# A change to a kernel

A Trainium2 kernel in raw Bass. Each change is traced through the code before it is run; then its result is given, and at the end why.

## The inputs

From the reference program:

~~~python
D_MODEL = 1024
BATCH = 1
SEQ = 256
DEPTH = 2
RMS_EPS = 1e-6
MIX_W = D_MODEL
A_HEADS = 4
A_HEAD_K = 128
A_HEAD_V = MIX_W // 2 // A_HEADS
A_KW = A_HEADS * A_HEAD_K
A_W = A_HEADS * A_HEAD_V
HGRN_CHUNK = 64
B_GROUPS = 4
B_W = MIX_W // 2
B_GROUP_DIM = B_W // B_GROUPS
GMLP_CHUNK = 128
EVEN_IN = 2 * A_KW + 2 * A_W + 2 * B_W
C_HEADS = 4
Q_LORA = 256
KV_LORA = 128
C_NOPE = 128
C_ROPE = 64
C_QK = C_NOPE + C_ROPE
C_V = MIX_W // 2 // C_HEADS
C_W = C_HEADS * C_V
ROPE_THETA = 10000.0
ATTN_Q_BLOCK = 128
D_HEADS = 4
D_HEAD_DIM = MIX_W // 2 // D_HEADS
D_W = D_HEADS * D_HEAD_DIM
MOBA_BLOCK = 256
MOBA_TOPK = 3
MOBA_Q_CHUNK = 64
ODD_IN = Q_LORA + KV_LORA + C_ROPE + 3 * D_W
PEER_HEADS = 8
PEER_N_KEYS = 128
PEER_N_EXPERTS = PEER_N_KEYS * PEER_N_KEYS
PEER_TOPK = 16
PEER_HALF = 128
PEER_QDIM = 2 * PEER_HALF
PEER_CHUNK = 128
GRID_W = 64
CTX_LEN = 256
N_MOD = 9
D_FF = 2816
A_HEADS_2 = 8
A_KV_HEADS = 2
A_HEAD_DIM = 64
WINDOW = 128
BLOCK = WINDOW
B_HEADS = 4
def setup_inputs(seed=0):
    out = dict(first_inputs(seed))
    for name, value in second_inputs(seed + 1).items():
        if name != "x":
            out[name + "_2"] = value
    return out
def setup_inputs(seed=0):
    import zlib
    import numpy as np
    out = dict(_drawn_inputs(seed))
    spreads = {}
    factors = {'l1_mla_cq_norm': 3.58,
     'l1_mla_q_norm': 3.876,
     'l1_mla_k_norm': 3.538,
     'l1_moba_q_norm': 4.386,
     'l1_moba_k_norm': 3.733,
     'b_mod_2': 5.022,
     'norm_g_2': 2.901,
     'w_a2_f_2': 3.355,
     'b_a_f_2': 8.0,
     'w_a2_b_2': 4.105,
     'b_a_b_2': 8.0,
     'sink_2': 64.0,
     'gla_g_2': 8.0,
     'pool_scale_2': 2.729}
    for name, (base, spread) in spreads.items():
        noise = np.random.default_rng([zlib.crc32(name.encode()), seed]).standard_normal(out[name].shape)
        drawn = base * np.exp(spread * noise) if base else spread * noise
        out[name] = jnp.asarray(drawn.astype(out[name].dtype))
    for name, factor in factors.items():
        out[name] = (out[name] * factor).astype(out[name].dtype)
    return out
~~~

## The kernel

This version passes the check below. Parts that the changes do not touch are left out, as marked.

~~~python
import math
from contextlib import ExitStack, contextmanager
import numpy as np
import concourse.bass as bass
from concourse import mybir
F32 = mybir.dt.float32
I32 = mybir.dt.int32
U32 = mybir.dt.uint32
F32R = mybir.dt.float32r
ALU = mybir.AluOpType
ACT = mybir.ActivationFunctionType
AX_X = mybir.AxisListType.X
P = 128
D = 1024
DC = D // P
T = 256
TT = T // P
EPS = 1e-6
NEG = -1.0e30
LOWEST = -3.0e38
PH, NK, PK = 8, 128, 16
# ... lines 22 to 29 stand in the diff
FT = FF // P
NMOD = 9
MT = NMOD * D // P
BC = 64
NBC = T // BC
WH, WD, WG = 8, 64, 2
COLS = [
    ("l0_norm_mix", 8), ("l0_hgrn_out_norm", 4), ("l0_norm_ffn", 8), ("l1_norm_mix", 8),
    ("l1_mla_cq_norm", 2), ("l1_mla_ckv_norm", 1), ("l1_norm_ffn", 8), ("c_2", 8), ("c_ctx_2", 8),
# ... lines 39 to 49 left out
ROW_AT, NROW = {}, 0
# ... lines 51 to 57 left out
def padded(nc, stack, name, shape, dt, to):
    tile = stack.enter_context(nc.sbuf_tensor(name, shape, dt))
    size = -(-math.prod(shape[1:]) * 4 // 32) * 32
    if size % to:
        stack.enter_context(nc.sbuf_tensor(f"{name}_pad", [P, (to - size % to) // 4], F32))
    return tile, -(-size // to) * to
def tile_in_lines(nc, stack, name, shape, dt=F32):
    return padded(nc, stack, name, shape, dt, LINE)[0]
def moving_tile(nc, stack, name, shape, dt=F32R):
# ... lines 67 to 70 left out
class Stage:
    def __init__(self, nc, ctx, name):
        self.nc, self.ctx, self.name, self.n_sems = nc, ctx, name, 0
    def sb(self, name, shape, dt=F32):
        return tile_in_lines(self.nc, self.ctx, f"{self.name}_{name}", shape, dt)
    def ps(self, name, shape):
        return self.ctx.enter_context(self.nc.psum_tensor(f"{self.name}_{name}", shape, F32))
    def sem(self, name):
        self.n_sems += 1
        return self.ctx.enter_context(
            self.nc.semaphore(f"{self.name}_{name}", STAGE_SEM + self.n_sems - 1))
# ... lines 82 to 84 left out
        st = Stage(nc, ctx, name)
# ... lines 86 to 89 left out
        self.eng, self.sem, self.n = eng, sem, 0
# ... lines 91 to 96 left out
def setup(nc, keep, dram, K):
    taken = 0
    def sb(name, shape, dt=F32):
        nonlocal taken
        tile, size = padded(nc, keep, name, shape, dt, 64)
        taken += size
        return tile
    K.x = sb("x_stream", [P, DC, T])
    K.xp = sb("x_normed", [P, 2, DC, T], F32R)
    K.cols = sb("cols", [P, NCOL])
    K.ones = sb("ones", [P, P])
    K.ident = sb("ident", [P, P])
    K.iota = sb("iota", [P, P])
    K.eps = sb("eps", [P, 1])
    K.lb = sb("lower_bound", [P, AH])
    K.nlb = sb("one_less_lower_bound", [P, AH])
    K.mod = [sb(f"mod{n}", [P, MT, 2 - n]) for n in range(2)]
    K.inv_freq = sb("inv_freq", [P, 32])
    K.cos, K.sin = sb("cos", [P, TT, 32]), sb("sin", [P, TT, 32])
    if (taken + MOVED) % LINE:
        sb("setup_end", [P, (LINE - (taken + MOVED) % LINE) // 4])
    K.col = lambda name: K.cols[:, COL_AT[name][0]:COL_AT[name][1]]
    K.row = lambda name: K.rows[:, ROW_AT[name][0]:ROW_AT[name][1]]
    with stage(nc, "setup") as st:
# ... lines 121 to 128 left out
        def _(sp):
            sp.dma_start(K.cols[:], dram["cols"]).then_inc(cols_in, 16)
            sp.dma_start(K.x[:], dram["x"]).then_inc(x_in, 16)
            at = ROW_AT["inv_freq"]
            sp.dma_start(K.inv_freq[:], dram["rows"][at[0]:at[1]].partition_broadcast(P)).then_inc(freq_in, 16)
# ... lines 134 to 136 left out
        def _(pool):
            pool.memset(K.ones[:], 1.0)
            pool.memset(K.eps[:], EPS)
            pool.memset(K.ident[:], 0.0).then_inc(cleared, 1)
# ... lines 141 to 143 left out
            pool.affine_select(out=K.ident[:], in_=K.ident[:], compare_op=ALU.not_equal, fill=1.0,
                               base=0, pattern=[[-1, P]], channel_multiplier=1).then_inc(filled, 1)
        @block.vector
        def _(dve):
# ... lines 148 to 152 left out
            dve.tensor_tensor(e[:], lg, mx2[:].unsqueeze(1).to_broadcast([P, 3, AH]),
                              ALU.subtract).then_inc(shifted, 1)
# ... lines 155 to 172 left out
class Norm:
    def __init__(self, st, K, tag, src, gain, shift=None, width=D, pair=None, raw=None, total=None):
        self.K, self.src, self.gain, self.shift, self.width = K, src, gain, shift, width
        self.pair, self.raw = pair, raw
# ... lines 177 to 181 left out
        self.sq = st.sb(f"{tag}_sq", [P, self.chunks, self.tokens])
# ... lines 183 to 186 left out
    def tensor(self, pe):
        for c in range(self.chunks):
            pe.wait_ge(self.squared_v if c % 2 else self.squared_a, c // 2 + 1)
            mm = pe.matmul(self.total, self.K.ones[:], self.sq[:, c], start=c == 0, stop=c == self.chunks - 1)
        mm.then_inc(self.summed, 1)
    def scalar_squares(self, act):
        for c in range(0, self.chunks, 2):
            act.activation(self.sq[:, c], self.src[:, c], ACT.Square).then_inc(self.squared_a, 1)
        act.activation(self.primed[:], self.K.eps[:], ACT.Sqrt)
    def vector_squares(self, dve):
        for c in range(1, self.chunks, 2):
            dve.tensor_tensor(self.sq[:, c], self.src[:, c], self.src[:, c], ALU.mult).then_inc(self.squared_v, 1)
    def scalar_root(self, act):
        act.wait_ge(self.summed, 1)
        act.activation(self.root[:], self.total, ACT.Sqrt, bias=self.K.eps[:], scale=1.0 / self.width)\
            .then_inc(self.rooted, 1)
# ... lines 203 to 206 left out
    def scalar_to(self, act, end):
        for c in range(self.scalar_at, end):
            act.wait_ge(self.scaled, c + 1)
            if self.shift is None:
                ins = cut_hi(act, self.pair[:, 0, c], self.sq[:, c])
            else:
                ins = act.activation(self.pair[:, 0, c], self.sq[:, c], ACT.Identity, bias=self.shift[:, c:c + 1])
                if c % 2:
                    ins = act.activation(self.sq[:, c], self.sq[:, c], ACT.Identity, bias=self.shift[:, c:c + 1])
            ins.then_inc(self.cut, 1)
        self.scalar_at = max(self.scalar_at, end)
    def vector_to(self, dve, end):
        for c in range(self.vector_at, end):
            for n in range(self.scaled_at, min(c + 3, self.chunks)):
                dve.scalar_tensor_tensor(out=self.sq[:, n], in0=self.src[:, n], scalar=self.gain[:, n:n + 1],
# ... lines 222 to 224 left out
            if self.pair is not None:
# ... lines 226 to 228 left out
                ins = dve.scalar_tensor_tensor(out=self.pair[:, 1, c], in0=self.sq[:, c], scalar=shift,
                                               in1=self.pair[:, 0, c].bitcast(F32), op0=ALU.add, op1=ALU.subtract)
            else:
                dve.wait_ge(self.scaled, c + 1)
                ins = dve.tensor_scalar(self.raw[:, c], self.sq[:, c], shift, None, ALU.add)
            ins.then_inc(self.done_v, 1)
        self.vector_at = max(self.vector_at, end)
    def gpsimd(self, pool):
        for c in range(1, self.chunks, 2):
            pool.wait_ge(self.cut, c + 1)
            cut_lo(pool, self.pair[:, 1, c], self.sq[:, c], self.pair[:, 0, c]).then_inc(self.done_p, 1)
    def wait_chunk(self, eng, c):
        eng.wait_ge(self.done_p if c % 2 else self.done_v, c // 2 + 1)
class HeadNorms:
    def __init__(self, st, K, sq, sums, out):
        self.K, self.sq, self.sums, self.out, self.n = K, sq, sums, out, sq.shape[1] // P
        self.summed, self.rooted, self.inverted, self.spread = (
# ... lines 246 to 255 stand in the diff
                           self.K.ident[:], start=True, stop=True)
        mm.then_inc(self.spread, 1)
    def scalar(self, act):
        act.wait_ge(self.summed, 1)
        act.activation(self.root[:], self.sums, ACT.Sqrt, bias=self.K.eps[:], scale=1.0 / P).then_inc(self.rooted, 1)
    def vector(self, dve):
        dve.wait_ge(self.rooted, 1)
        dve.reciprocal(self.rstd[:], self.root[:]).then_inc(self.inverted, 1)
class Cut:
    def __init__(self, st, tag, v, pair):
        self.v, self.pair, self.chunks = v, pair, v.shape[1]
        self.cut, self.done_v, self.done_p = (st.sem(f"{tag}_{x}") for x in ("cut", "done_v", "done_p"))
        self.scalar_at = self.vector_at = 0
    def tensor(self, pe):
        pass
# ... lines 271 to 274 left out
    def scalar_root(self, act):
        pass
    def vector_root(self, dve):
        pass
    def scalar_to(self, act, end):
        for c in range(self.scalar_at, end):
            cut_hi(act, self.pair[:, 0, c], self.v[:, c]).then_inc(self.cut, 1)
        self.scalar_at = max(self.scalar_at, end)
    def vector_to(self, dve, end):
        for c in range(self.vector_at, end):
            if c % 2 == 0:
                dve.wait_ge(self.cut, c + 1)
                cut_lo(dve, self.pair[:, 1, c], self.v[:, c], self.pair[:, 0, c]).then_inc(self.done_v, 1)
        self.vector_at = max(self.vector_at, end)
    def gpsimd(self, pool):
        for c in range(1, self.chunks, 2):
            pool.wait_ge(self.cut, c + 1)
            cut_lo(pool, self.pair[:, 1, c], self.v[:, c], self.pair[:, 0, c]).then_inc(self.done_p, 1)
# ... lines 293 to 298 left out
class Units:
# ... lines 300 to 308 left out
    def view(self, buf, n):
        b, c0, c1 = self.units[n]
        blk = self.blocks[b]
        k, size = blk.x.shape[0], (c1 - c0) * blk.width
# ... lines 313 to 325 left out
def project(nc, name, blocks, sources=lambda st: (), loads=(), ahead=None):
    raws, pairs = Units.RAWS, 3
    with stage(nc, name) as st:
        loaded = [st.sem(f"loaded{s}") for s in range(raws)]
        cut, ready, product, evacuated, hi_out = (
            st.sem(x) for x in ("cut", "ready", "product", "evacuated", "hi_out"))
# ... lines 332 to 341 left out
        def wait_ready(eng, n):
            if n == 0:
                eng.wait_ge(ready_0, 1)
            else:
                eng.wait_ge(ready, n)
        @block.sync
        def _(sp):
# ... lines 349 to 352 left out
            for n, (dst, source) in enumerate(loads):
                sp.dma_start(dst, source).then_inc(others, 16)
                sp.wait_ge(others, 16 * (n + 1))
        @block.tensor
        def _(pe):
# ... lines 358 to 360 left out
            for n, (b, c0, c1) in enumerate(units):
# ... lines 362 to 383 left out
                mm.then_inc(product, 1)
# ... lines 385 to 395 left out
        def _(act):
            def evacuate(b):
# ... lines 398 to 400 left out
                act.wait_ge(product, last_of[b] + 1)
# ... lines 402 to 411 left out
            for n in range(len(units)):
                if n >= stream.preloaded:
                    act.wait_ge(loaded[n % raws], 16 * (n // raws + (0 if stream.preloaded else 1)))
                if n >= pairs:
                    act.wait_ge(product, n - pairs + 1)
# ... lines 417 to 428 left out
        def _(dve):
            def evacuate(b):
                blk = blocks[b]
                if blk.form == "+":
                    dve.wait_ge(product, last_of[b] + 1)
# ... lines 434 to 446 left out
            for n in range(len(units)):
                if n:
                    dve.wait_ge(cut, n + 1)
                    cut_lo(dve, view(lo[:, n % pairs], n)[0], view(raw[:, n % raws], n)[0],
                           view(hi[:, n % pairs], n)[0]).then_inc(ready, 1)
# ... lines 452 to 458 left out
def residual_units(K, ring, w, gate=None):
# ... lines 460 to 463 left out
def hgrn_gmlp(nc, K, dram):
    with ExitStack() as keep:
        def sb(name, shape, dt=F32):
            return tile_in_lines(nc, keep, name, shape, dt)
        q, f, og = sb("hg_q", [P, AH, T]), sb("hg_f", [P, AH, T]), sb("hg_og", [P, AH, T])
        v, u, gv = sb("hg_v", [P, TT, 512]), sb("hg_u", [P, 4, T]), sb("hg_gv", [P, TT, 512])
        mix = sb("hg_mix", [P, DC, T])
        K.rows = sb("hg_rows", [P, NROW])
# ... lines 472 to 474 left out
            Proj(w, 512, 512, x, "f", f[:], ACT.Sigmoid),
            Proj(w, 1024, 512, x, "t", v[:], ACT.Silu),
            Proj(w, 1536, 512, x, "f", og[:], ACT.Silu),
            Proj(w, 2048, 512, x, "f", u[:], ACT.Gelu_apprx_tanh),
            Proj(w, 2560, 512, x, "t", gv[:], ACT.Gelu_apprx_tanh),
        ], lambda st: [Norm(st, K, "n", K.x, K.col("l0_norm_mix"), pair=K.xp)],
            [(K.rows[:], dram["rows"].partition_broadcast(P))])
        out = residual_units(K, sb("l0_ring", [P, Units.RAWS, UNIT]), dram["l0_w_out"])
# ... lines 483 to 550 stand in the diff
            chain = Chain(dve, v_step)
            for h in range(AH):
                ins = dve.tensor_scalar(f[:, h], f[:, h], K.nlb[:, h:h + 1], K.lb[:, h:h + 1], ALU.mult, ALU.add)
            chain(ins)
# ... lines 555 to 663 stand in the diff
class Gmlp:
    GROUPS = 4
    def __init__(self, st, K, dram, u, gv, mix):
        self.K, self.dram, self.u, self.gv, self.mix = K, dram, u, gv, mix
        self.w_in, self.kept, self.squared, self.summed, self.rooted, self.v_step, self.normed, self.mixed = (
            st.sem(f"gmlp_{x}") for x in ("w_in", "kept", "squared", "summed", "rooted", "v_step", "normed", "mixed"))
        self.w, self.wc = (st.sb(f"gmlp_{x}", [P, self.GROUPS, P]) for x in ("w", "wc"))
        self.sq = st.sb("gmlp_sq", [P, TT * self.GROUPS, P])
# ... lines 672 to 675 left out
    def gpsimd(self, pool):
        pool.wait_ge(self.w_in, 16)
        pool.affine_select(out=self.wc[:], in_=self.w[:], compare_op=ALU.is_ge, fill=0.0, base=0,
                           pattern=[[0, self.GROUPS], [1, P]], channel_multiplier=-1).then_inc(self.kept, 1)
    def scalar_squares(self, act):
        act.activation(self.sq[:], self.g4, ACT.Square).then_inc(self.squared, 1)
    def scalar_root(self, act):
        act.wait_ge(self.summed, 1)
        act.activation(self.root[:], self.ss[:], ACT.Sqrt, bias=self.K.eps[:], scale=1.0 / P).then_inc(self.rooted, 1)
    def vector_norm(self, dve):
        chain = Chain(dve, self.v_step)
        dve.wait_ge(self.squared, 1)
        dve.tensor_reduce(self.ss[:], self.sq[:], AX_X, ALU.add).then_inc(self.summed, 1)
        dve.wait_ge(self.rooted, 1)
        chain(dve.reciprocal(self.rstd[:], self.root[:]))
        chain(dve.tensor_tensor(self.g4, self.g4,
                                self.rstd[:].unsqueeze(2).to_broadcast([P, TT * self.GROUPS, P]), ALU.mult))
        dve.tensor_tensor(self.gv[:], self.gv[:], self.K.row("l0_gmlp_v_norm").unsqueeze(1)
                          .to_broadcast([P, TT, 512]), ALU.mult).then_inc(self.normed, 1)
    def tensor(self, pe, acc):
        pe.wait_ge(self.kept, 1)
        pe.wait_ge(self.normed, 1)
        bias = self.K.row("l0_gmlp_b_s")
        for g in range(self.GROUPS):
            for n in range(TT):
                out = acc[:, g, n * P:(n + 1) * P]
                pe.matmul(out, self.gv[:, n, g * P:(g + 1) * P], self.wc[:, g, :], start=True, stop=False)
                mm = pe.matmul(out, self.K.ones[0:1, :], bias[0:1, g * P:(g + 1) * P], start=False, stop=True)
        mm.then_inc(self.mixed, 1)
    def vector_gate(self, dve, acc):
        dve.wait_ge(self.mixed, 1)
        dve.tensor_tensor(self.mix[:, 4:8], acc[:], self.u[:], ALU.mult)
# ... lines 708 to 724 left out
def peer_scores(nc, name, keys, q, ring, down, raw, beside):
    with stage(nc, f"{name}_s") as st:
        product, copied = st.sem("product"), st.sem("copied")
# ... lines 728 to 740 left out
        def _(pe):
            for n in range(TT * 4):
                t, b = divmod(n, 4)
                if n >= 4:
                    pe.wait_ge(copied, n - 3)
                for j in range(4):
                    hp, ts = 4 * b + j, slice(t * P, (t + 1) * P)
                    mm = pe.matmul(acc[:, n % 4, j], q[:, hp, ts], keys[:, hp], start=True, stop=True)
                mm.then_inc(product, 1)
        @block.scalar
        def _(act):
            for n in range(TT * 4):
                t, b = divmod(n, 4)
                act.wait_ge(product, n + 1)
                act.activation(s[:, t, 4 * b:4 * b + 4], acc[:, n % 4], ACT.Copy).then_inc(copied, 1)
# ... lines 756 to 759 left out
def peer_experts(nc, K, name, layer, dram, raw, ring):
# ... lines 761 to 773 left out
    with stage(nc, f"{name}_e") as st:
# ... lines 775 to 778 left out
        hi_down, lo_pool, lo_vector, product, gelued, used, ones = (
            st.sem(x) for x in ("hi_down", "lo_pool", "lo_vector", "product", "gelued", "used", "ones"))
        v_step, shifted, exped, chosen, turned, copied = (
            st.sem(x) for x in ("v_step", "shifted", "exped", "chosen", "turned", "copied"))
        hot, hot_w, routed, weighted = (st.sem(x) for x in ("hot", "hot_w", "routed", "weighted"))
        hi_up, lo_up, hi_h, lo_h, out_sum = (st.sem(x) for x in ("hi_up", "lo_up", "hi_h", "lo_h", "out_sum"))
# ... lines 785 to 791 left out
        at = 0
# ... lines 793 to 802 left out
        pos, half = (part(PH * PK).bitcast(U32).rearrange("p (h k) -> p h k", k=PK) for _ in range(2))
        halff = part(PH * PK).rearrange("p (h k) -> p h k", k=PK)
        pick = choice[:, 0:2].rearrange("p n (t e) -> p n t e", t=TT)
# ... lines 806 to 810 left out
        o_ps = st.ps("o", [P, DC, T])
        conds = [s_ps, c_ps]
        g_ps = o_ps[:, 4:].rearrange("p (k c) t -> p k (c t)", k=G_RING)
        t_ps = o_ps[:, 4:7, :]
# ... lines 815 to 869 left out
        def _(pe):
            def score(n, k, lo_sem, before, freed=None, freed_before=0):
# ... lines 872 to 882 left out
                mm.then_inc(product, 1)
# ... lines 884 to 897 left out
            mm.then_inc(turned, 1)
# ... lines 899 to 917 left out
            def accumulate(i, k, first=False):
# ... lines 919 to 921 left out
                for c in range(DC):
                    w = hi[:, k % 2, c * P:(c + 1) * P]
                    pe.matmul(o_ps[:, c], w, h_hi[:, k % 2], start=first and c % 2 == 0, stop=False,
                              skip_group_check=True)
# ... lines 926 to 930 left out
                mm.then_inc(out_sum, 1)
# ... lines 932 to 939 left out
        def _(act):
            def cut_down(i, k, first=False, preloaded=False):
                if not preloaded:
                    act.wait_ge(down_in[k], i * 16)
                if not first:
                    act.wait_ge(product, i * RAWS + k - 1)
# ... lines 946 to 1126 left out
def attend(nc, K, name, heads, keys, chunks_of, mask, next_units=None):
    units = [(h, t) for h in heads for t in range(TT)]
    with stage(nc, name) as st:
        scored, masked, shifted, exped, normed = (
            st.sem(x) for x in ("scored", "masked", "shifted", "exped", "normed"))
        turned, copied, product, stored, v_step = (
            st.sem(x) for x in ("turned", "copied", "product", "stored", "v_step"))
# ... lines 1134 to 1141 left out
        t_ps = st.ps("t", [P, 2, 512])
        o_ps = st.ps("o", [P, 2, 512])
# ... lines 1144 to 1151 left out
        def _(pe):
# ... lines 1153 to 1168 left out
            def combine(n):
# ... lines 1170 to 1173 left out
                at = h.out.base_partition() if callable(h.out.base_partition) else h.out.base_partition
# ... lines 1175 to 1220 left out
        def _(act):
# ... lines 1222 to 1239 left out
            def store(n):
                h, t = units[n]
                at = h.out.base_partition() if callable(h.out.base_partition) else h.out.base_partition
# ... lines 1243 to 1254 left out
        self.x, self.gain, self.rope, self.half = x, gain, rope, half
def token_norm_rope(nc, K, name, items, turns, beside=None):
    with stage(nc, name) as st:
        squared, summed, rooted, v_step = (st.sem(x) for x in ("squared", "summed", "rooted", "v_step"))
        done, turned, copied = (st.sem(x) for x in ("done", "turned", "copied"))
# ... lines 1260 to 1262 left out
        sq = st.sb("sq", [P, 2, TT * most])
# ... lines 1264 to 1267 left out
        t_ps = st.ps("t", [P, 4, 512])
# ... lines 1269 to 1297 left out
        def _(dve):
# ... lines 1299 to 1306 left out
            for n, it in enumerate(items):
# ... lines 1308 to 1322 left out
                half = it.half
# ... lines 1324 to 1353 left out
class Angles:
    def __init__(self, st, K, dram):
        self.K, self.dram = K, dram
        self.pos_in, self.v_step, self.reduced = (st.sem(f"angles_{x}") for x in ("pos_in", "v_step", "reduced"))
        self.pos, self.whole = st.sb("pos", [P, TT], I32), st.sb("whole", [P, TT, 32], I32)
# ... lines 1359 to 1364 left out
    def vector(self, dve):
# ... lines 1366 to 1368 left out
        posf, ang, turn, whole, wholef, tmp, rest = (
            self.posf, self.ang, self.turn, self.whole, self.wholef, self.tmp, self.rest)
        chain = Chain(dve, self.v_step)
# ... lines 1372 to 1393 left out
def mla_moba(nc, K, dram):
    with ExitStack() as keep:
        def sb(name, shape, dt=F32):
            return tile_in_lines(nc, keep, f"mla_{name}", shape, dt)
        cq, ckv, kpe = sb("cq", [P, 2, T]), sb("ckv", [P, 1, T]), sb("kpe", [P, TT, ROPE])
        qd, kd, vd = sb("qd", [P, TT, 512]), sb("kd", [P, TT, 512]), sb("vd", [P, TT, 512])
        cqn = moving_tile(nc, keep, "mla_cqn", [P, 2, 2, T])
        ckvn = moving_tile(nc, keep, "mla_ckvn", [P, 2, 1, T])
        qc, kc = sb("qc", [P, TT, CH, QK]), sb("kc", [P, TT, CH, QK])
        kv = sb("kv", [P, TT, CH, 2 * P])
        qt, kt = sb("qt", [P, 8, T]), sb("kt", [P, 8, T])
# ... lines 1405 to 1407 left out
        K.rows = sb("rows", [P, NROW])
# ... lines 1409 to 1426 left out
        with stage(nc, "mla_keys") as st:
            cleared, half = st.sem("cleared"), st.sem("half")
# ... lines 1429 to 1435 left out
            def _(pool):
                pool.memset(causal[:], 0.0).then_inc(cleared, 1)
                pool.wait_ge(cleared, 1)
                pool.affine_select(out=causal[:], in_=causal[:], compare_op=ALU.is_ge, fill=NEG, base=0,
                                   pattern=[[P, TT], [-1, T]], channel_multiplier=1)
# ... lines 1441 to 1461 left out
        self.K, self.layer, self.m = K, layer, K.mod[layer]
# ... lines 1463 to 1478 left out
        K, layer, m = self.K, self.layer, self.m
# ... lines 1480 to 1495 left out
    def __init__(self, x, gain, shift, gate, pair, load=None):
        self.x, self.gain, self.shift, self.gate, self.pair, self.load = x, gain, shift, gate, pair, load
def swiglu(nc, K, name, wi, wo, streams):
    n_s = len(streams)
    raws = 4
    with stage(nc, name) as st:
# ... lines 1502 to 1504 left out
        hi_1, lo_1, product, silued, gated, g_hi, g_lo = (
            st.sem(x) for x in ("hi_1", "lo_1", "product", "silued", "gated", "g_hi", "g_lo"))
        lo_0 = st.sem("lo_0")
        hi_2, lo_2, out_sum = (st.sem(x) for x in ("hi_2", "lo_2", "out_sum"))
# ... lines 1509 to 1720 left out
        def sb(name, shape, dt=F32):
            return tile_in_lines(nc, keep, f"wg_{name}", shape, dt)
        mix = sb("mix", [P, DC, T])
        K.rows = sb("rows", [P, NROW])
# ... lines 1725 to 1788 left out
        self.K, self.dram, self.zg, self.la = K, dram, zg, la
        self.loaded, self.product, self.biased, self.absed, self.exped, self.logged, self.v_step = (
            st.sem(f"decays_{x}") for x in
            ("loaded", "product", "biased", "absed", "exped", "logged", "v_step"))
# ... lines 1793 to 1797 left out
    def tensor(self, pe):
        pe.wait_ge(self.loaded, 16)
        for n in range(4):
            d, s = divmod(n, 2)
            for f in range(2):
                mm = pe.matmul(self.acc[:, n, f * T:(f + 1) * T], self.w[:, d, f * P:(f + 1) * P],
                               self.zg[:, d, s], start=True, stop=True)
        mm.then_inc(self.product, 1)
# ... lines 1806 to 1820 left out
        chain = Chain(dve, self.v_step)
        dve.wait_ge(self.logged, 1)
        chain(dve.scalar_tensor_tensor(out=self.neg[:], in0=self.z[:], scalar=0.0, in1=self.ab[:], op0=ALU.min,
                                       op1=ALU.subtract))
# ... lines 1825 to 1827 left out
        made, v_step, decayed, exped = (st.sem(x) for x in ("made", "v_step", "decayed", "exped"))
        keyed, turned, copied, summed = (st.sem(x) for x in ("keyed", "turned", "copied", "summed"))
        queried = st.sem("queried")
        preloaded = [st.sem(f"preloaded{n}") for n in range(Units.RAWS)]
        scored, selected, stated, out_sum = (st.sem(x) for x in ("scored", "selected", "stated", "out_sum"))
        squared = st.sem("squared")
# ... lines 1834 to 1840 left out
        att2 = st.sb("att", [P, 2, 2, 2, TT, P])
        ket = st.sb("ket", [P, 2, 2, TT, P])
        carry = st.sb("carry", [P, 2, P])
        states2 = st.sb("states", [P, 2, NBC, 2, P])
        sq, gated = st.sb("sq", [P, 2, 2, T]), st.sb("gated", [P, 2, 2, T])
        t_ps = st.ps("t", [P, 2, 512])
        d_ps = st.ps("d", [P, 4, 512])
        o_ps = st.ps("o", [P, 2, 2, T])
        block = st.ctx.enter_context(nc.Block())
        head_norms = HeadNorms(st, K, sq[:].rearrange("p a b t -> p (a b t)"), d_ps[:, 0, 0:4 * TT],
                               t_ps[:].rearrange("p a t -> p (a t)"))
# ... lines 1852 to 2017 left out
        w_in, inv_in, cleared, v_step, product, ready = (
            st.sem(x) for x in ("w_in", "inv_in", "cleared", "v_step", "product", "ready"))
# ... lines 2020 to 2077 left out
        first = Stream(K.x, M.gain(0), M.shift(0), M.gate(0), K.xp)
# ... lines 2079 to 2118 left out
        K = Store()
# ... lines 2120 to 2130 left out
    half = np.arange(ROPE // 2, dtype=np.float32) / (ROPE // 2)
# ... lines 2132 to 2135 left out
    at = [(np.floor(t / 64)[:, None] * freqs).astype(np.float32), ((t % 64)[:, None] * freqs).astype(np.float32)]
# ... lines 2137 to 2178 left out
~~~

## The check

Each version is built for the chip and then run in the instruction-level simulator with its race detector on. The run must end, and the outputs must be finite and agree with the reference within bounds. A version can fail by a data race, a semaphore race, a deadlock, NaN or inf, wrong values, a read of memory that it has not written, or a refusal by the build. The simulator fills memory that was never written with NaN and refuses most reads of bytes that still belong to an earlier tile. The race detector takes semaphore waits and drains, with what follows from them, as order. Queue order serves between TensorE's matmuls and transposes, except in the row-tile case below; on another engine it does not order a compute instruction's write after an earlier compute instruction's read, whatever the distance. It also counts as data races, when nothing orders them, two engines on one PSUM bank and 32-partition quadrant, reads included; two matmuls from different row tiles of one tiling mode into one bank and quadrant; and two Pool instructions in which different Q7 cores both read or both write the same 16 partitions, the cores being counted from each operand's start partition. A wait on an engine's compute instruction covers its earlier compute instructions. Most reads of SBUF or PSUM bytes last written under another tensor's name are refused, padding included.

## Change 1, to the kernel above

~~~diff
--- before.py
+++ after.py
@@ -22,8 +22,7 @@
 HP = 2 * PH
 TOKS = 4
 RAWS = 4
-AH, HC = 4, 32
-NB = T // HC
+AH, HC, NL = 4, 8, 5
 CH, NOPE, ROPE = 4, 128, 64
 QK = NOPE + ROPE
 FF = 2816
@@ -246,10 +245,14 @@
             st.sem(f"heads_{x}") for x in ("summed", "rooted", "inverted", "spread"))
         self.root, self.rstd = (st.sb(f"heads_{x}", [P, self.n]) for x in ("root", "rstd"))
     def tensor(self, pe):
+        self.tensor_sums(pe)
+        self.tensor_spread(pe)
+    def tensor_sums(self, pe):
         for i in range(self.n):
             mm = pe.matmul(self.sums[:, i:i + 1], self.sq[:, i * P:(i + 1) * P], self.K.ones[:, 0:1],
                            start=True, stop=True)
         mm.then_inc(self.summed, 1)
+    def tensor_spread(self, pe):
         pe.wait_ge(self.inverted, 1)
         for i in range(self.n):
             mm = pe.matmul(self.out[:, i * P:(i + 1) * P], self.rstd[:, i:i + 1].to_broadcast([P, P]),
@@ -483,68 +486,79 @@
         hgrn(nc, K, q, f, v, og, mix, lambda st: Gmlp(st, K, dram, u, gv, mix), out)
         project_residual(nc, K, "l0_out", out, mix)
 def hgrn(nc, K, q, f, v, og, mix, gmlp, next_units):
+    LEVELS = NL - 1
     with stage(nc, "hgrn") as st:
         v_step, masked, ready, product = (st.sem(x) for x in ("v_step", "masked", "ready", "product"))
-        scored, turned, copied, state_add = (st.sem(x) for x in ("scored", "turned", "copied", "state_add"))
-        state, added, out_sum, squared = (st.sem(x) for x in ("state", "added", "out_sum", "squared"))
-        decay, ready_p = st.sem("decay"), st.sem("ready_p")
-        SPLIT = AH * NB // 2
+        scored, turned, decay, cummed = (st.sem(x) for x in ("scored", "turned", "decay", "cummed"))
+        moved, kept, leveled, picked = (st.sem(x) for x in ("moved", "kept", "leveled", "picked"))
+        across, out_sum, squared, gated_o = (st.sem(x) for x in ("across", "out_sum", "squared", "gated_o"))
         cum = st.sb("cum", [P, AH, T])
-        inner = st.sb("inner", [P, AH, T])
-        first = st.sb("first", [P, AH, T])
-        qd = st.sb("qd", [P, AH, T])
         decays = st.sb("decays", [P, 2, AH, T])
-        decayed = decays[:, (HC - 1) % 2]
         pair = st.sb("pair", [P, 2, AH, T])
+        qd = [st.sb(f"qd{n}", [P, AH, T]) for n in range(LEVELS)]
+        kd = [decays[:, (HC - 1) % 2]] + [st.sb(f"kd{n}", [P, AH, T]) for n in range(1, LEVELS)]
+        q_last, k_last = st.sb("q_last", [P, AH, P]), st.sb("k_last", [P, AH, P])
+        tots = [st.sb(f"tot{n}", [P, AH * T // (HC << n)]) for n in range(1, LEVELS)]
         onehot = st.sb("onehot", [P, HC, HC])
         score = st.sb("score", [HC, AH, T])
         own = st.sb("own", [P, P // HC])
-        own2 = st.sb("own2", [P, P // HC])
-        diag = st.sb("diag", [P, AH * TT, P // HC, HC])
-        kt = st.sb("kt", [P, AH * TT, P])
-        states = st.sb("states", [P, NB, AH, P])
-        startm = st.sb("startm", [P, HC])
+        masks = st.sb("masks", [P, LEVELS, P])
+        att = st.sb("att", [P, AH * TT, P])
+        att_last = st.sb("att_last", [P, AH, P])
         sq = st.sb("sq", [P, AH, T])
         gated = st.sb("gated", [P, AH, T])
         a_ps = st.ps("a", [P, AH, T])
-        t_ps = st.ps("t", [P, AH, T])
-        d_ps = st.ps("d", [P, 2, 512])
         o_ps = st.ps("o", [P, AH, T])
+        l_ps = st.ps("l", [P, 2, 2 * 512])
         preloaded = [st.sem(f"preloaded{n}") for n in range(Units.RAWS)]
-        head_norms = HeadNorms(st, K, sq[:].rearrange("p h t -> p (h t)"), d_ps[:, 1, 0:AH * TT],
+        head_norms = HeadNorms(st, K, sq[:].rearrange("p h t -> p (h t)"), l_ps[:, 0, 512:512 + AH * TT],
                                a_ps[:].rearrange("p h t -> p (h t)"))
         gmlp = gmlp(st)
-        at_ps = d_ps[:, 0, 0:AH * TT * HC].rearrange("p (n t) -> p n t", t=HC)
+        gmlp_ps = l_ps[:, 1].rearrange("p (g t) -> p g t", t=T)
+        at_ps = a_ps[:, 0, 0:AH * TT * HC].rearrange("p (n t) -> p n t", t=HC)
+        last_ps = l_ps[:, 0, 0:AH * P].rearrange("p (h t) -> p h t", t=P)
         block = st.ctx.enter_context(nc.Block())
         chunk = lambda a: a.rearrange("p h (b t) -> p (h b) t", t=HC)
+        MASKED = 6 + 2 * LEVELS + 2
+        def halves(a, n):
+            size = HC << n
+            return a.rearrange("p h (b two t) -> p (h b) two t", two=2, t=size)
+        def whole(n):
+            a = chunk(cum[:])[:, :, HC - 1] if n == 0 else tots[n - 1][:]
+            return a.rearrange("p (b two) -> p b two", two=2)
         @block.sync
         def _(sp):
             gmlp.sync(sp)
             next_units.preload(sp, preloaded)
         @block.gpsimd
         def _(pool):
+            seconds = [masks[:, n].rearrange("p (b two t) -> p b two t", two=2, t=HC << n)[:, :, 1]
+                       for n in range(LEVELS)]
             pool.memset(onehot[:], 0.0).then_inc(masked, 1)
             pool.memset(own[:], 1.0).then_inc(masked, 1)
-            pool.memset(startm[:], 0.0).then_inc(masked, 1)
+            pool.memset(masks[:], 0.0).then_inc(masked, 1)
             pool.wait_ge(masked, 3)
             pool.affine_select(out=onehot[:], in_=onehot[:], compare_op=ALU.not_equal, fill=1.0, base=0,
                                pattern=[[1, HC], [-1, HC]], channel_multiplier=0).then_inc(masked, 1)
-            pool.affine_select(out=own2[:], in_=own[:], compare_op=ALU.is_ge, fill=0.0, base=0,
+            pool.affine_select(out=own[:], in_=own[:], compare_op=ALU.is_ge, fill=0.0, base=0,
                                pattern=[[-HC, P // HC]], channel_multiplier=1).then_inc(masked, 1)
-            pool.affine_select(out=startm[:], in_=startm[:], compare_op=ALU.not_equal, fill=1.0, base=0,
-                               pattern=[[1, HC]], channel_multiplier=0).then_inc(masked, 1)
+            for n in range(LEVELS):
+                ins = pool.memset(seconds[n], 1.0)
+            ins.then_inc(masked, 1)
             pool.wait_ge(masked, 6)
-            pool.affine_select(out=own[:], in_=own2[:], compare_op=ALU.is_ge, fill=0.0, base=HC - 1,
+            pool.affine_select(out=own[:], in_=own[:], compare_op=ALU.is_ge, fill=0.0, base=HC - 1,
                                pattern=[[HC, P // HC]], channel_multiplier=-1).then_inc(masked, 1)
-            qc = chunk(q[:])
-            for i in range(HC):
-                pool.wait_ge(decay, i + 1)
-                if i >= 2:
-                    pool.wait_ge(product, i - 1)
-                pool.tensor_tensor(chunk(pair[:, i % 2])[:, 0:SPLIT, 0:i + 1],
-                                   chunk(decays[:, i % 2])[:, 0:SPLIT, 0:i + 1],
-                                   qc[:, 0:SPLIT, i:i + 1].to_broadcast([P, SPLIT, i + 1]), ALU.mult)\
-                    .then_inc(ready_p, 1)
+            for n in range(LEVELS):
+                size = HC << n
+                pool.affine_select(out=seconds[n], in_=seconds[n], compare_op=ALU.is_ge, fill=0.0, base=0,
+                                   pattern=[[-2 * size, P // (2 * size)], [0, size]], channel_multiplier=1)\
+                    .then_inc(masked, 1)
+            pool.wait_ge(masked, 7 + LEVELS)
+            for n in range(LEVELS):
+                size = HC << n
+                pool.affine_select(out=seconds[n], in_=seconds[n], compare_op=ALU.is_ge, fill=0.0, base=size - 1,
+                                   pattern=[[2 * size, P // (2 * size)], [0, size]], channel_multiplier=-1)\
+                    .then_inc(masked, 1)
             gmlp.gpsimd(pool)
         @block.vector
         def _(dve):
@@ -555,109 +569,146 @@
             for n in range(2):
                 ins = dve.tensor_scalar(decays[:, n], f[:], -1.0, 1.0, ALU.mult, ALU.add)
             chain(ins)
-            dve.wait_ge(masked, 7)
-            starts = startm[:].unsqueeze(1).to_broadcast([P, AH * NB, HC])
-            chain(dve.tensor_tensor(chunk(first[:]), chunk(f[:]), starts, ALU.mult))
-            chain(dve.tensor_tensor(inner[:], f[:], first[:], ALU.subtract))
-            chain(dve.tensor_tensor_scan(cum[:].rearrange("p h t -> p (h t)"),
-                                         inner[:].rearrange("p h t -> p (h t)"),
-                                         first[:].rearrange("p h t -> p (h t)"), 0.0, ALU.mult, ALU.add))
-            dve.tensor_tensor(qd[:], q[:], cum[:], ALU.mult)
-            qc, fc = chunk(q[:]), chunk(f[:])
-            dve.engine_nop().then_inc(decay, 1)
+            qc, fc, cc = chunk(q[:]), chunk(f[:]), chunk(cum[:])
+            n_blocks = AH * T // HC
             for i in range(HC):
                 src, dst = chunk(decays[:, (i + 1) % 2]), chunk(decays[:, i % 2])
+                if i >= 2:
+                    dve.wait_ge(ready, i - 1)
                 if i:
-                    if i >= 2:
-                        dve.wait_ge(ready_p, i - 1)
                     dve.tensor_tensor(dst[:, :, 0:i], src[:, :, 0:i],
-                                      fc[:, :, i:i + 1].to_broadcast([P, AH * NB, i]), ALU.mult).then_inc(decay, 1)
-                    dve.wait_ge(decay, i + 1)
+                                      fc[:, :, i:i + 1].to_broadcast([P, n_blocks, i]), ALU.mult).then_inc(decay, 1)
+                    dve.wait_ge(cummed, i)
+                    dve.tensor_tensor(cc[:, :, i:i + 1], cc[:, :, i - 1:i], fc[:, :, i:i + 1], ALU.mult)\
+                        .then_inc(cummed, 1)
+                    dve.wait_ge(decay, i)
+                else:
+                    dve.tensor_copy(cc[:, :, 0:1], fc[:, :, 0:1]).then_inc(cummed, 1)
                 if i >= 2:
                     dve.wait_ge(product, i - 1)
-                dve.tensor_tensor(chunk(pair[:, i % 2])[:, SPLIT:, 0:i + 1], dst[:, SPLIT:, 0:i + 1],
-                                  qc[:, SPLIT:, i:i + 1].to_broadcast([P, AH * NB - SPLIT, i + 1]), ALU.mult)\
-                    .then_inc(ready, 1)
+                dve.tensor_tensor(chunk(pair[:, i % 2])[:, :, 0:i + 1], dst[:, :, 0:i + 1],
+                                  qc[:, :, i:i + 1].to_broadcast([P, n_blocks, i + 1]), ALU.mult).then_inc(ready, 1)
+            dve.wait_ge(cummed, HC)
+            dve.tensor_tensor(qd[0][:], q[:], cum[:], ALU.mult).then_inc(moved, 1)
+            def move(n):
+                size = HC << n
+                if n:
+                    dve.wait_ge(kept, n)
+                dve.wait_ge(moved, n + 1)
+                if n < LEVELS - 1:
+                    shape = [P, AH * T // (2 * size), size]
+                    dve.tensor_tensor(halves(qd[n + 1][:], n)[:, :, 1], halves(qd[n][:], n)[:, :, 1],
+                                      whole(n)[:, :, 0:1].to_broadcast(shape), ALU.mult)
+                    chain(dve.tensor_tensor(tots[n][:], whole(n)[:, :, 0], whole(n)[:, :, 1], ALU.mult))
+                    dve.tensor_tensor(halves(kd[n + 1], n)[:, :, 0], halves(kd[n], n)[:, :, 0],
+                                      whole(n)[:, :, 1:2].to_broadcast(shape), ALU.mult).then_inc(moved, 1)
+                else:
+                    by_tile = lambda a: a.rearrange("p (h t) two -> p h t two", h=AH)
+                    shape = [P, AH, size]
+                    dve.tensor_tensor(q_last[:, :, size:], qd[n][:, :, P + size:],
+                                      by_tile(whole(n))[:, :, 1, 0:1].to_broadcast(shape), ALU.mult)
+                    dve.tensor_tensor(k_last[:, :, 0:size], kd[n][:, :, 0:size],
+                                      by_tile(whole(n))[:, :, 0, 1:2].to_broadcast(shape), ALU.mult).then_inc(moved, 1)
+            def pick(n):
+                dve.wait_ge(leveled, n + 1)
+                dve.wait_ge(picked, n + 1)
+                dve.copy_predicated(att[:], masks[:, n].bitcast(U32).unsqueeze(1).to_broadcast([P, AH * TT, P]),
+                                    l_ps[:, n % 2].rearrange("p (n t) -> p n t", t=P)).then_inc(picked, 1)
+            move(0)
+            move(1)
+            dve.wait_ge(masked, 7 + 2 * LEVELS)
+            dve.wait_ge(turned, 1)
+            by_block = [P, AH * TT, P // HC, HC]
+            dve.tensor_tensor(att[:].rearrange("p n (j t) -> p n j t", t=HC), at_ps.unsqueeze(2).to_broadcast(by_block),
+                              own[:].unsqueeze(1).unsqueeze(3).to_broadcast(by_block), ALU.mult).then_inc(picked, 1)
+            move(2)
+            pick(0)
+            move(3)
+            for n in range(1, LEVELS):
+                pick(n)
             gmlp.vector_norm(dve)
-            chain(dve.memset(states[:, 0], 0.0))
-            for b in range(NB - 1):
-                dve.wait_ge(state_add, b + 1)
-                for h in range(AH):
-                    t = b * HC + HC - 1
-                    ins = dve.scalar_tensor_tensor(out=states[:, b + 1, h], in0=states[:, b, h],
-                                                   scalar=cum[:, h, t:t + 1],
-                                                   in1=d_ps[:, b % 2, h * P:(h + 1) * P],
-                                                   op0=ALU.mult, op1=ALU.add)
-                ins.then_inc(state, 1)
-                dve.wait_ge(state, b + 1)
-            dve.wait_ge(turned, 2)
-            dve.tensor_tensor(
-                diag[:], at_ps.unsqueeze(2).to_broadcast([P, AH * TT, P // HC, HC]),
-                own[:].unsqueeze(1).unsqueeze(3).to_broadcast([P, AH * TT, P // HC, HC]), ALU.mult)\
-                .then_inc(added, 1)
-            dve.wait_ge(squared, 1)
+            dve.wait_ge(out_sum, 1)
             for h in range(AH):
                 g = K.col("l0_hgrn_out_norm")[:, h:h + 1]
                 ins = dve.scalar_tensor_tensor(out=gated[:, h], in0=o_ps[:, h], scalar=g, in1=og[:, h],
                                                op0=ALU.mult, op1=ALU.mult)
-            chain(ins)
+            ins.then_inc(gated_o, 1)
             head_norms.vector(dve)
+            gmlp.vector_gate(dve, gmlp_ps)
             dve.wait_ge(head_norms.spread, 1)
+            dve.wait_ge(gated_o, 1)
             dve.tensor_tensor(mix[:, 0:AH], a_ps[:], gated[:], ALU.mult)
-            gmlp.vector_gate(dve, t_ps)
         @block.tensor
         def _(pe):
-            pe.wait_ge(masked, 7)
+            pe.wait_ge(masked, 6)
             for i in range(HC):
                 pe.wait_ge(ready, i + 1)
-                pe.wait_ge(ready_p, i + 1)
                 for half in range(2):
                     hs = slice(half * 2, half * 2 + 2)
                     mm = pe.matmul(chunk(a_ps[0:HC, hs])[:, :, 0:i + 1], onehot[:, i, :],
                                    chunk(pair[:, i % 2, hs])[:, :, 0:i + 1],
                                    start=i == 0, stop=i == HC - 1, skip_group_check=True)
                 mm.then_inc(product, 1)
-            for h in range(AH):
-                for t in range(TT):
-                    mm = pe.transpose(t_ps[:, h, t * P:(t + 1) * P], decayed[:, h, t * P:(t + 1) * P], K.ident[:])
-            mm.then_inc(turned, 1)
-            pe.wait_ge(copied, 1)
-            for b in range(NB - 1):
-                t, at = b * HC // P, b * HC % P
-                if b >= 2:
-                    pe.wait_ge(state, b - 1)
+            def level(n):
+                pe.wait_ge(moved, n + 1)
+                if n:
+                    pe.wait_ge(kept, n)
+                if n >= 2:
+                    pe.wait_ge(picked, n)
                 for h in range(AH):
-                    mm = pe.matmul(d_ps[:, b % 2, h * P:(h + 1) * P], kt[at:at + HC, h * TT + t, :],
-                                   v[at:at + HC, t, h * P:(h + 1) * P], start=True, stop=True)
-                mm.then_inc(state_add, 1)
+                    for t in range(TT):
+                        ts = slice(t * P, (t + 1) * P)
+                        at = (h * TT + t) * P
+                        mm = pe.matmul(l_ps[:, n % 2, at:at + P], kd[n][:, h, ts], qd[n][:, h, ts],
+                                       start=True, stop=True)
+                mm.then_inc(leveled, 1)
+            level(0)
             pe.wait_ge(scored, 1)
-            pe.wait_ge(state, NB - 1)
             for h in range(AH):
                 for t in range(TT):
                     mm = pe.transpose(at_ps[:, h * TT + t, :], score[:, h, t * P:(t + 1) * P], K.ident[0:HC, 0:HC])
             mm.then_inc(turned, 1)
-            pe.wait_ge(added, 1)
+            for n in range(1, LEVELS):
+                level(n)
+            pe.wait_ge(moved, LEVELS + 1)
+            pe.wait_ge(kept, LEVELS)
+            pe.wait_ge(picked, LEVELS)
+            for h in range(AH):
+                mm = pe.matmul(last_ps[:, h], k_last[:, h], q_last[:, h], start=True, stop=True)
+            mm.then_inc(leveled, 1)
+            pe.wait_ge(picked, LEVELS + 1)
             for h in range(AH):
                 for t in range(TT):
-                    pe.matmul(o_ps[:, h, t * P:(t + 1) * P], v[:, t, h * P:(h + 1) * P],
-                              diag[:, h * TT + t].rearrange("p j t -> p (j t)"),
-                              start=h % 2 == 0 and t == 0, stop=False, skip_group_check=True)
+                    pe.matmul(o_ps[:, h, t * P:(t + 1) * P], v[:, t, h * P:(h + 1) * P], att[:, h * TT + t],
+                              start=h % 2 == 0 and t == 0, stop=t == 0, skip_group_check=True)
+            pe.wait_ge(across, 1)
             for h in range(AH):
-                for b in range(1, NB):
-                    mm = pe.matmul(o_ps[:, h, b * HC:(b + 1) * HC], states[:, b, h], qd[:, h, b * HC:(b + 1) * HC],
-                                   start=False, stop=True, skip_group_check=True)
+                mm = pe.matmul(o_ps[:, h, P:], v[:, 0, h * P:(h + 1) * P], att_last[:, h],
+                               start=False, stop=True, skip_group_check=True)
             mm.then_inc(out_sum, 1)
             pe.wait_ge(squared, 1)
-            head_norms.tensor(pe)
-            gmlp.tensor(pe, t_ps)
+            head_norms.tensor_sums(pe)
+            gmlp.tensor(pe, gmlp_ps)
+            head_norms.tensor_spread(pe)
         @block.scalar
         def _(act):
             gmlp.scalar_squares(act)
-            gmlp.scalar_root(act)
-            act.wait_ge(turned, 1)
-            act.activation(kt[:].rearrange("p (h t) k -> p h (t k)", t=TT), t_ps[:], ACT.Copy).then_inc(copied, 1)
             act.wait_ge(product, HC)
             act.activation(score[:], a_ps[0:HC], ACT.Copy).then_inc(scored, 1)
+            for n in range(LEVELS - 1):
+                act.wait_ge(moved, n + 1)
+                if n:
+                    act.wait_ge(kept, n)
+                act.activation(halves(qd[n + 1][:], n)[:, :, 0], halves(qd[n][:], n)[:, :, 0], ACT.Copy)
+                act.activation(halves(kd[n + 1], n)[:, :, 1], halves(kd[n], n)[:, :, 1], ACT.Copy).then_inc(kept, 1)
+            act.wait_ge(moved, LEVELS)
+            act.wait_ge(kept, LEVELS - 1)
+            half = HC << (LEVELS - 1)
+            act.activation(q_last[:, :, 0:half], qd[LEVELS - 1][:, :, P:P + half], ACT.Copy)
+            act.activation(k_last[:, :, half:], kd[LEVELS - 1][:, :, half:P], ACT.Copy).then_inc(kept, 1)
+            act.wait_ge(leveled, LEVELS + 1)
+            act.activation(att_last[:], last_ps, ACT.Copy).then_inc(across, 1)
+            gmlp.scalar_root(act)
             act.wait_ge(out_sum, 1)
             act.activation(sq[:], o_ps[:], ACT.Square).then_inc(squared, 1)
             head_norms.scalar(act)
~~~

### Trace

1. Hunks, in order.
 - Constants: `HC` 32 to 8, `NB` gone, `NL = 5`, so `LEVELS = 4`.
 - `HeadNorms.tensor` is split into `tensor_sums` and `tensor_spread`.
 - `hgrn` allocations: states, kt and diag go. `qd` x4, `kd` x4, `q_last`, `k_last`, `tots`, `masks`, `att`, `att_last` come. PSUM is now `a_ps`, `o_ps`, `l_ps`; `at_ps`, `last_ps`, `gmlp_ps` and the head sums are views. Semaphores `cummed`, `moved`, `kept`, `leveled`, `picked`, `across`, `gated_o` are new.
 - Pool: builds masks and no longer makes pairs.
 - Vector: the decay loop also makes `cum`; then `move`, `pick`, and a new tail order.
 - Tensor: the levels, the last cross-tile product, the output sums.
 - Scalar: the score copy, the half copies, `att_last`, the tail.

2. Space. `[P, AH, T]` is 4096 bytes. Old: cum, inner, first, qd 16384; decays and pair 16384; onehot 4096; score 4096; diag 4096; kt 4096; states 16384; sq and gated 8192: 73728. New: cum 4096; decays and pair 16384; qd 16384; kd1..3 12288; q_last and k_last 4096; onehot 256; score 4096; masks 2048; att 4096; att_last 2048; sq and gated 8192: 73984, plus about 0.5 KiB of totals. Growth is under 1 KiB before line padding. PSUM: a 2 banks, o 2, l 4, exactly 8.

3. `masked`. Three memsets give 3. Two selects and the last of the `seconds` memsets give 6. The second `own` select gives 7, four selects give 11 = `7 + LEVELS`, four more give 15 = `7 + 2 * LEVELS`. Tensor needs only `onehot`, covered by 6. The mask for n keeps 2·size·b <= p <= 2·size·b + size-1 in query columns of the second half. That is the wanted block. `MASKED = 16` is never waited for.

4. Decay loop. i=0: `cc[0]` copied, cummed 1; pair[0] made, ready 1. i=1: decays[1][0:1] = decays[0][0:1]·f1, decay 1; `cummed >= 1`, then 2. i=2: `ready >= 1` covers the pair read of decays[0] at i=0, and the read of decays[0] by the product at i=1 was covered by `decay >= 1`. `product >= 1` frees pair[0]. i=7: ready 6, decay 7, product 6, cummed 8. The final `cummed >= 8` stands before `qd[0]`. kd[0] = decays[1] is right, since 7 % 2 = 1. No hazard stays open here.

5. Score matmuls. `a_ps[0:8, hs]` is one bank per half. Start at i=0 clears the bank's bits; column s is first written at i=s, so it overwrites there and accumulates afterwards, with `onehot` adding zero to the other rows. This agrees with the Trainium skill's account of `has_written` in PSUM.

6. Does `move` have correct shapes? n=0: 128 chunks, `whole(0)` is [P,64,2], tots[0] has 64. n=1: [P,32,2], tots[1] has 32. n=2: [P,16,2], tots[2] has 16. n=3: [P,8,2], split to 4 heads x 2 tiles; `q_last[:, :, 64:]` takes tile 1's first-half total and `k_last[:, :, 0:64]` tile 0's second-half total. Right. `chain` follows each total before the next read. `halves(kd[n + 1], n)` takes a tile without `[:]`; nothing printed refuses that.

7. `moved`/`kept`: qd[0] gives moved 1, moves give 2, 3, 4, 5. Scalar gives kept 1, 2, 3 in its loop and 4 afterwards. Level n waits moved n+1 and kept n, so both halves of qd[n] and kd[n] exist. The last product waits moved 5 and kept 4. All reachable.

8. `leveled`/`picked`. The diagonal gives picked 1, pick(0..3) give 2..5. Level 2 writes l_ps[0] after picked 2 (pick 0), level 3 writes l_ps[1] after picked 3 (pick 1), `last_ps` after picked 4 (pick 2). Vector order move 0, 1, diagonal, move 2, pick 0, move 3, pick 1, 2, 3: pick(0) needs leveled 1, produced before `scored`; the diagonal needs turned 1, whose `scored` needs only product 8. No cycle. The masked copy takes one PSUM input.

9. Banks through the middle. a_ps is 0-1, o_ps 2-3, l_ps[0] 4-5, l_ps[1] 6-7, by order of allocation. The transposes into bank 0 follow `scored`. While Vector reads 6-7 in pick(3), Scalar may read bank 4 for `att_last`; different banks, and pick(2) on bank 4 ended before the matmuls behind leveled 5. The head sums sit in bank 5, and gmlp in 6-7 after picked 5. `tensor_spread` writes 0-1 after the diagonal's read. All separate or ordered.

10. Output sums: start on the even head's t=0 clears the bank; other column groups find clear bits and overwrite. The cross term adds to columns P: after `across`. `out_sum` becomes 1. Values agree.

11. Tail. Who reads `o_ps` after `out_sum`? Scalar: `act.wait_ge(out_sum, 1)` then `act.activation(sq[:], o_ps[:], ACT.Square).then_inc(squared, 1)`. Vector: `dve.wait_ge(out_sum, 1)` then `dve.scalar_tensor_tensor(out=gated[:, h], in0=o_ps[:, h], ...)`. The removed line was `dve.wait_ge(squared, 1)`, which put Vector's read after Scalar's. Does anything else order them? Scalar's preceding `gmlp.scalar_root` increments gmlp's `rooted`, which Vector waits for in `vector_norm`, but that precedes the Square. Vector's `gated_o` is waited for only by Vector itself. `squared` is now waited for only by Tensor. The first edge from Scalar's Square to Vector is in `head_norms.vector`, after all four reads.

12. Heads 0 and 1 lie in o_ps's first bank, 2 and 3 in its second; both engines use all 128 partitions. The Trainium skill's PSUM page says ScalarE read with VectorE read on one bank and quadrant raises a collision and mostly returns wrong data. Both engines are released by the same increment, so the overlap is unordered on every schedule.

13. Deadlock in the rest: Tensor does the sums, gmlp, then the spread; Vector inverts, gates gmlp after `mixed`, then waits `spread`. Reachable. `wait_ge(gated_o, 1)` covers the gated read.

14. Weighing. Arithmetic, counts, space and slots all closed. One fault remains: concurrent Scalar and Vector reads of both `o_ps` banks, with no edge once `squared` was dropped from Vector's path. The forecast is that the race detector reports this PSUM bank conflict.

Verdict before the run: it fails with a data race (chance of passing: 4 in 100).

### Result

The version failed with a data race.

~~~text
PsumBankConflict: PSUM bank conflict (core 0): DVE READ(hgrn_o) and the earlier Activation READ(hgrn_o) both use PSUM bank 2, partitions 0-31, and nothing orders them: the earlier instruction is Activation instruction #58 and engine DVE is only synchronized with Activation instructions through #57.
Prior Instruction I-1234 : ACT Activation wait:S[hgrn_out_sum]>=1 out=[dt.float32@hgrn_sq_set:[[1024, 128], [1, 1024]]] in=[dt.float32@hgrn_o_set:[[1024, 128], [1, 1024]], 0, 1, 0] func=ActivationFunctionType.Square  update:S[hgrn_squared]++1
Current Instruction I-1064 : DVE TensorScalarPtr wait:S[hgrn_out_sum]>=1 out=[dt.float32@hgrn_gated_set:[[1024, 128], [1, 256]]] in=[dt.float32@hgrn_o_set:[[1024, 128], [1, 256]], dt.float32@cols_set+8:[[280, 128], [1, 1]], dt.float32@hg_og_set:[[1024, 128], [1, 256]]] op0=AluOpType.mult reverse0=False op1=AluOpType.mult reverse1=False apply_transpose=False is_tensor_scalar_addr=False is_scalar_tensor_tensor=True is_tensor_tensor_scan=False negate_second_output=False 
~~~

## Trying a fix

Steps 11 and 12 found this fault: DVE I-1064, the gated product, and Activation I-1234 (#58), the Square, share bank 2 after the same `hgrn_out_sum`, with DVE synchronized only through #57. The gated loop must wait for `squared`, which itself follows `out_sum`.

~~~diff
--- before.py
+++ after.py
@@ -628,5 +628,5 @@
                 pick(n)
             gmlp.vector_norm(dve)
-            dve.wait_ge(out_sum, 1)
+            dve.wait_ge(squared, 1)
             for h in range(AH):
                 g = K.col("l0_hgrn_out_norm")[:, h:h + 1]
~~~

Scalar's Square finishes with both banks of `o_ps` before Vector reads them, and its own wait for `out_sum` keeps the matmuls ahead. No count or space changes. The Square needs nothing from the gated loop: `rooted` of gmlp is raised before it, so no cycle forms. Tensor's head sums may overlap the gated reads, but they use bank 5. The remaining risk is a later fault in the reordered tail or wrong values that the first message hid. Chance of passing: 94 in 100.

The patched version passed the check.

The run confirms that waiting on `squared` is enough for the whole check; the patched version was not run on a chip. The patch cures the fault by putting Vector's reads after the Square. It takes back one line of the change, and the overlap of those two reads that it gives up is the fault itself. Letting Scalar wait for `gated_o` before the Square would order the pair the other way round.

## Why change 1 failed

The deciding rule is that two reads by different engines on one PSUM bank and quadrant conflict where nothing orders them. The check states it and the Trainium skill's PSUM page confirms it. Before the change Vector's own wait on `squared` protected these reads. A chip would be harmed if the reads overlap: that page measured `PSUM_COLLISION` and wrong data for ScalarE read with VectorE read. This kernel on a chip: not run.

The trace in hindsight. The forecast was right. Steps 11 and 12 decided it, and both hold. The space sums recount to 73728 and 73984 bytes, and the counts of 15 for `masked`, 5 for `moved`, 4 for `kept` and 5 for `picked` hold. The pass of the patched version, with one wait changed, settles the open doubts in the simulator: the `halves(kd[n + 1], n)` operands build, the slot waits on `l_ps` are enough, there is no deadlock, and the level arithmetic agrees with the reference. Step 9's bank places follow allocation order, and the bank that the message gives for `hgrn_o` fits them.

To carry over. When a rewrite replaces a wait on one reader's completion with a wait on the producer, check whether two engines now read the same PSUM bank and quadrant unordered, since read against read conflicts there.
